# A change to a kernel

A Trainium2 kernel in Tile. Each change is traced through the code before it is run; then its result is given, and at the end why.

## The inputs

From the reference program:

~~~python
D_MODEL = 1024
BATCH = 1
SEQ = 256
DEPTH = 2
MEM_LEN = 256
CHUNK = 64
Q_BLOCK = 128
ROPE_THETA = 10000.0
EPS = 1e-6
NEG_BIG = -1e30
DIFF_HEADS = 8
DIFF_HD = 64
DIFF_VD = 2 * DIFF_HD
DIFF_W = DIFF_HEADS * DIFF_VD
LRU_W = D_MODEL
LRU_BLOCKS = 8
LRU_BW = LRU_W // LRU_BLOCKS
CONV_W = 4
RG_C = 8.0
XATTN_HEADS = 4
XATTN_HD = D_MODEL // XATTN_HEADS
XATTN_W = XATTN_HEADS * XATTN_HD
N_BRANCH = 3
D_FF = 4 * D_MODEL
IN_SPLITS = (
    2 * DIFF_HEADS * DIFF_HD,
    2 * DIFF_HEADS * DIFF_HD,
    DIFF_W,
    LRU_W,
    LRU_W,
    XATTN_W,
    N_BRANCH * D_MODEL,
)
N_IN = sum(IN_SPLITS)
kernel_name = 'hybrid_diffattn_rglru_memxattn_gated'
_drawn_inputs = setup_inputs
def setup_inputs(seed: int = 0) -> dict:
    key = jax.random.key(seed)
    ks = iter(jax.random.split(key, 40))
    f32 = jnp.float32
    def nrm(shape, scale):
        return jax.random.normal(next(ks), shape, f32) * scale
    def gain(shape):
        return 1.0 + 0.05 * jax.random.normal(next(ks), shape, f32)
    x = jax.random.normal(next(ks), (BATCH, SEQ, D_MODEL), f32)
    mem = jax.random.normal(next(ks), (BATCH, MEM_LEN, D_MODEL), f32)
    u = jax.random.uniform(next(ks), (DEPTH, LRU_W), f32, minval=0.9, maxval=0.999)
    a0 = u ** (1.0 / RG_C)
    rg_lambda = jnp.log(a0) - jnp.log1p(-a0)
    return {
        'x': x,
        'mem': mem,
        'norm_mix_pre': gain((DEPTH, D_MODEL)),
        'norm_mix_post': gain((DEPTH, D_MODEL)),
        'norm_mlp_pre': gain((DEPTH, D_MODEL)),
        'norm_mlp_post': gain((DEPTH, D_MODEL)),
        'norm_mem': gain((DEPTH, D_MODEL)),
        'w_in': nrm((DEPTH, D_MODEL, N_IN), D_MODEL ** -0.5),
        'b_gate': nrm((DEPTH, N_BRANCH, D_MODEL), 0.1),
        'lambda_q1': nrm((DEPTH, DIFF_HD), 0.1),
        'lambda_k1': nrm((DEPTH, DIFF_HD), 0.1),
        'lambda_q2': nrm((DEPTH, DIFF_HD), 0.1),
        'lambda_k2': nrm((DEPTH, DIFF_HD), 0.1),
        'diff_subln': gain((DEPTH, DIFF_VD)),
        'conv_w': nrm((DEPTH, CONV_W, LRU_W), CONV_W ** -0.5),
        'conv_b': nrm((DEPTH, LRU_W), 0.02),
        'rg_wa': nrm((DEPTH, LRU_BLOCKS, LRU_BW, LRU_BW), LRU_BW ** -0.5),
        'rg_ba': nrm((DEPTH, LRU_W), 0.1),
        'rg_wi': nrm((DEPTH, LRU_BLOCKS, LRU_BW, LRU_BW), LRU_BW ** -0.5),
        'rg_bi': nrm((DEPTH, LRU_W), 0.1),
        'rg_lambda': rg_lambda,
        'w_kv_mem': nrm((DEPTH, D_MODEL, 2 * XATTN_W), D_MODEL ** -0.5),
        'w_proj_attn': nrm((DEPTH, DIFF_W, D_MODEL), DIFF_W ** -0.5),
        'w_proj_lru': nrm((DEPTH, LRU_W, D_MODEL), LRU_W ** -0.5),
        'w_proj_mem': nrm((DEPTH, XATTN_W, D_MODEL), XATTN_W ** -0.5),
        'w_out': nrm((DEPTH, D_MODEL, D_MODEL), D_MODEL ** -0.5),
        'w_mlp_up': nrm((DEPTH, D_MODEL, D_FF), D_MODEL ** -0.5),
        'w_mlp_down': nrm((DEPTH, D_FF, D_MODEL), D_FF ** -0.5),
    }
def setup_inputs(seed=0):
    import zlib
    import numpy as np
    out = dict(_drawn_inputs(seed))
    spreads = {}
    factors = {'norm_mem': 6.607,
     'lambda_k1': 13.75,
     'rg_ba': 28.264,
     'rg_bi': 13.903,
     'diff_subln': 5.463,
     'conv_b': 4.204,
     'lambda_q2': 8.0,
     'lambda_k2': 8.0,
     'rg_wa': 2.879}
    for name, (base, spread) in spreads.items():
        noise = np.random.default_rng([zlib.crc32(name.encode()), seed]).standard_normal(out[name].shape)
        drawn = base * np.exp(spread * noise) if base else spread * noise
        out[name] = __import__('jax').numpy.asarray(drawn.astype(out[name].dtype))
    for name, factor in factors.items():
        out[name] = (out[name] * factor).astype(out[name].dtype)
    return out
~~~

## The kernel

This version passes the check below. Lines that stand in the diff are not repeated here, as marked.

~~~python
import math
from contextlib import ExitStack
import concourse.bass as bass
import concourse.tile as tile
from concourse import mybir
from concourse._compat import with_exitstack
from concourse.masks import make_identity
F32 = mybir.dt.float32
F32R = mybir.dt.float32r
I32 = mybir.dt.int32
AF = mybir.ActivationFunctionType
ALU = mybir.AluOpType
AX = mybir.AxisListType
DEPTH = 2
D = 1024
S = 256
HEADS = 8
XH = 4
EPS = 1e-6
NEG_BIG = -1e30
# ... lines 21 to 34 stand in the diff
        for j in range(4):
            out += [("g%d" % b, j), (pj, j)]
    out += [("wo", j) for j in range(4)]
    return out
def kv_plan(l):
    return [("mk", j) for j in range(4)] + [("mv", j) for j in range(4)]
def full_plan():
    out = []
    for l in range(DEPTH):
        out += [(l,) + c for c in layer_plan(l)]
        if l + 1 < DEPTH:
            out += [(l + 1,) + c for c in kv_plan(l + 1)[:4]]
        out += [(l, "up", j) for j in range(16)]
        out += [(l, "dn", j) for j in range(16)]
        if l + 1 < DEPTH:
            out += [(l + 1,) + c for c in kv_plan(l + 1)[4:]]
    return out
@with_exitstack
def trunk(ctx, tc, x_in, mem_in, w_in, par_in, lamv_in, post_in, rope_in, out):
    nc = tc.nc
# ... lines 55 to 62 stand in the diff
    ps_sc = ctx.enter_context(tc.tile_pool(name="pssc", bufs=1, space=bass.MemoryType.PSUM))
    ps_at = ctx.enter_context(tc.tile_pool(name="psat", bufs=2, space=bass.MemoryType.PSUM))
    def a8(name, dt=F32):
        return p_a8.tile([128, 2048], dt, tag="a8", name=name)
    def f8(t):
        return t.rearrange("p (k n) -> p k n", k=8)
    def tmp(name, dt=F32):
        return p_tmp.tile([128, 512], dt, tag="tmp", name=name)
    def sm(name, n):
        return p_sm.tile([128, n], F32, tag="sm_" + name, name=name)
    def sc():
        return ps_sc.tile([128, 1024], F32, tag="sc", name="sc")
    def acc():
        return ps_acc.tile([128, 512], F32, tag="acc", name="acc")
    def at():
# ... lines 78 to 90 stand in the diff
        t = a8("mem%d" % l)
        for i in range(2):
            nc.sync.dma_start(out=t[:, i * 1024:(i + 1) * 1024], in_=mem_in[i * 128:(i + 1) * 128, :])
        mem_t[l] = t
    load_mem(0)
    xt = const.tile([128, 2, 1024], F32, name="xt")
    for i in range(2):
        nc.sync.dma_start(out=xt[:, i, :], in_=x_in[i * 128:(i + 1) * 128, :])
    plan = full_plan()
    state = {"dma": 0, "split": 0, "use": 0}
    raw_t, hl_t = {}, {}
    def issue_dma(i):
        if plan[i][1] == "rg":
            t = a8("rgw")
        else:
# ... lines 106 to 143 stand in the diff
            dve.tensor_tensor(lo, src, hi.bitcast(F32), op=ALU.subtract)
# ... lines 145 to 169 stand in the diff
        a = sm("na", n)
        dve.tensor_scalar(v, ss, mul, EPS, op0=ALU.mult, op1=ALU.add)
        dve.tensor_scalar(y.bitcast(I32), v.bitcast(I32), 1, None, op0=ALU.logical_shift_right)
        dve.tensor_scalar(y.bitcast(I32), y.bitcast(I32), -1, 0x5F3759DF, op0=ALU.mult, op1=ALU.add)
        for _ in range(3):
            dve.tensor_tensor(a, y, y, op=ALU.mult)
# ... lines 176 to 226 stand in the diff
        dve.tensor_scalar(nba, par[:, :, P_BA, :], -1.0, None, op0=ALU.mult)
        dve.tensor_scalar(hbi, par[:, :, P_BI, :], 0.5, None, op0=ALU.mult)
        dve.tensor_scalar(hbg, par[:, :, P_BG:P_BG + 3, :], 0.5, None, op0=ALU.mult)
        lm = par[:, :, P_LAM, :]
        e = sm("spe", npar).rearrange("p (l k) -> p l k", l=DEPTH)
        s = sm("sps", npar).rearrange("p (l k) -> p l k", l=DEPTH)
        q = sm("spq", npar).rearrange("p (l k) -> p l k", l=DEPTH)
        o = sm("spo", npar).rearrange("p (l k) -> p l k", l=DEPTH)
        act.activation(out=e, in_=lm, func=AF.Abs)
        act.activation(out=e, in_=e, func=AF.Exp, scale=-1.0)
        dve.tensor_scalar(s, e, 2.0, None, op0=ALU.add)
        dve.reciprocal(s, s)
        dve.tensor_tensor(s, s, e, op=ALU.mult)
        dve.tensor_tensor(q, s, s, op=ALU.mult)
        dve.tensor_scalar(o, q, 1.0 / 13, 1.0 / 11, op0=ALU.mult, op1=ALU.add)
        for d in (9, 7, 5, 3, 1):
            dve.tensor_tensor(o, o, q, op=ALU.mult)
            dve.tensor_scalar(o, o, 1.0 / d, None, op0=ALU.add)
        dve.tensor_tensor(o, o, s, op=ALU.mult)
# ... lines 246 to 252 stand in the diff
        act.activation(out=sv, in_=sv, func=AF.Exp)
        for l in range(DEPTH):
            li = 0.8 - 0.6 * math.exp(-0.3 * l)
            dve.tensor_tensor(lam[:, l:l + 1], sv[:, 2 * l:2 * l + 1], sv[:, 2 * l + 1:2 * l + 2], op=ALU.subtract)
# ... lines 257 to 273 stand in the diff
        mh, ml = mhat.pop(l)
# ... lines 275 to 286 stand in the diff
        kh, kl = (f8(t) for t in kmem.pop(l))
        vh, vl = (t.rearrange("p (t n) -> p t n", t=2) for t in vmem.pop(l))
        yh, yl = ym
        for h in range(XH):
            ps = at()
            for t in range(2):
                o = ps[:, t * 256:(t + 1) * 256]
                ts = slice(t * 128, (t + 1) * 128)
                n = 0
                for k in (2 * h, 2 * h + 1):
                    for a, b in ((qh, kh), (qh, kl), (ql, kh)):
                        pe.matmul(o, a[:, k, ts], b[:, k, :], start=(n == 0), stop=(n == 5))
                        n += 1
            nm = sm("xnm", 2)
            dve.tensor_reduce(nm, ps.rearrange("p (t n) -> p t n", t=2), axis=AX.X, op=ALU.max, negate=True)
            e = tmp("xe")
            s = sm("xs", 2)
            for t in range(2):
                act.activation(out=e[:, t * 256:(t + 1) * 256], in_=ps[:, t * 256:(t + 1) * 256], func=AF.Exp,
                               bias=nm[:, t:t + 1], accum_out=s[:, t:t + 1])
            r = sm("xr", 2)
            dve.reciprocal(r, s)
            for t in range(2):
                dve.tensor_scalar(e[:, t * 256:(t + 1) * 256], e[:, t * 256:(t + 1) * 256], r[:, t:t + 1], None,
                                  op0=ALU.mult)
            yield
            pt = at()
            for m in range(2):
                for t in range(2):
                    pe.transpose(pt[:, m * 256 + t * 128:m * 256 + (t + 1) * 128],
                                 e[:, t * 256 + m * 128:t * 256 + (m + 1) * 128], ident)
            ph, pl = tmp("xph", F32R), tmp("xpl", F32R)
            split_to(ph, pl, pt)
            yield
            po = at()
            for i in range(2):
                o = po[:, i * 256:(i + 1) * 256]
                fs = slice((2 * h + i) * 128, (2 * h + i + 1) * 128)
                n = 0
                for m in range(2):
                    ms = slice(m * 256, (m + 1) * 256)
                    for a, b in ((vh, ph), (vh, pl), (vl, ph)):
                        pe.matmul(o, a[:, m, fs], b[:, ms], start=(n == 0), stop=(n == 5))
                        n += 1
            sl = slice(h * 512, (h + 1) * 512)
            split_to(yh[:, sl], yl[:, sl], po)
            yield
    def conv(l, j, ps, xc):
        for i in range(2):
            f = 2 * j + i
            o = f8(xc)[:, f, :]
            z = ps[:, i * 256:(i + 1) * 256]
            cw = [par[:, l, P_CONV + c, f:f + 1] for c in range(4)]
            act.activation(out=o, in_=z, func=AF.Identity, scale=cw[3], bias=par[:, l, P_CB, f:f + 1])
            for c in (2, 1, 0):
                d = 3 - c
# ... lines 343 to 369 stand in the diff
            for i in range(2):
                f = 2 * j + i
                pe.matmul(pi[:, i * 256:(i + 1) * 256], wv[:, 1, f, :], xv[:, f, :], start=True, stop=True)
            for i in range(2):
# ... lines 374 to 393 stand in the diff
        yield
        yh, yl = yl_
        for j in range(4):
            sl = slice(j * 512, (j + 1) * 512)
            dve.scalar_tensor_tensor(xc[:, sl], xc[:, sl], 0.5, g2[:, sl], op0=ALU.mult, op1=ALU.mult)
            split_to(yh[:, sl], yl[:, sl], xc[:, sl])
            yield
    def rope_T(which, n, t, ps, dst):
        cs = rope[:, t, 2 * which, :].unsqueeze(1).to_broadcast([128, 8, 64])
        sn = rope[:, t, 2 * which + 1, :]
        z = ps.rearrange("p (g d) -> p g d", g=8)
        m1, m2 = tmp("rp1"), tmp("rp2")
        v1, v2 = (m.rearrange("p (g d) -> p g d", g=8) for m in (m1, m2))
        dve.tensor_tensor(v1, z, cs, op=ALU.mult)
        dve.tensor_tensor(v2[:, :, 0:32], z[:, :, 32:64], sn[:, 0:32].unsqueeze(1).to_broadcast([128, 8, 32]), op=ALU.mult)
        dve.tensor_tensor(v2[:, :, 32:64], z[:, :, 0:32], sn[:, 32:64].unsqueeze(1).to_broadcast([128, 8, 32]), op=ALU.mult)
        dve.tensor_tensor(m1, m1, m2, op=ALU.add)
        pt = at()
        for i in range(4):
            pe.transpose(pt[:, i * 128:(i + 1) * 128], m1[:, i * 128:(i + 1) * 128], ident)
        act.copy(f8(dst)[:, 4 * n:4 * n + 4, t * 128:(t + 1) * 128], pt.rearrange("p (h t) -> p h t", h=4))
    def attn(l, qT, kT, va, ya):
        qv, kv = f8(qT), f8(kT)
        vv = va.rearrange("p (t n) -> p t n", t=2)
        yh, yl = (f8(t) for t in ya)
        for g in range(2):
            pts = []
            for h in range(4 * g, 4 * g + 4):
                pb = []
                ps = sc().rearrange("p (c n) -> p c n", c=2)
                for b in range(2):
                    nk = 128 * (b + 1)
                    sv = ps[:, :, 128 * b:128 * b + nk]
                    for c in range(2):
                        cs = slice(64 * c, 64 * c + 64)
                        pe.matmul(sv[:, c, :], qv[cs, h, b * 128:(b + 1) * 128], kv[cs, h, 0:nk],
                                  start=True, stop=True)
                    dve.memset(sv[0:64, :, nk - 64:nk], NEG_BIG)
                    nm = sm("anm", 2)
                    dve.tensor_reduce(nm, sv, axis=AX.X, op=ALU.max, negate=True)
                    e = tmp("ae")
                    ss = sm("as", 2)
                    for c in range(2):
                        act.activation(out=e[:, c * nk:(c + 1) * nk], in_=sv[:, c, :], func=AF.Exp,
                                       bias=nm[:, c:c + 1], accum_out=ss[:, c:c + 1])
                    r = sm("ar", 2)
                    dve.reciprocal(r, ss)
                    dve.tensor_scalar(e[:, nk:2 * nk], e[:, nk:2 * nk], r[:, 1:2], lam[:, l:l + 1], op0=ALU.mult,
                                      op1=ALU.mult)
                    dve.scalar_tensor_tensor(e[:, 0:nk], e[:, 0:nk], r[:, 0:1], e[:, nk:2 * nk], op0=ALU.mult,
                                             op1=ALU.subtract)
                    pb.append(e)
                    yield
                pt = at()
# ... lines 448 to 454 stand in the diff
            for b in range(2):
                po = at()
                for i in range(4):
                    h = 4 * g + i
                    o = po[:, i * 128:(i + 1) * 128]
                    hs = slice(h * 128, (h + 1) * 128)
                    for m in range(b + 1):
                        c0 = 128 * (b + m)
                        pe.matmul(o, pts[i][:, c0:c0 + 128], vv[:, m, hs], start=(m == 0), stop=(m == b))
                sq = tmp("asq")
                act.activation(out=sq, in_=po, func=AF.Square)
                ss = sm("ass", 4)
                dve.tensor_reduce(ss, sq.rearrange("p (h d) -> p h d", h=4), axis=AX.X, op=ALU.add)
                r = rsqrt(ss, 4, 1.0 / 128)
                o = tmp("ao")
                dve.tensor_tensor(o.rearrange("p (h d) -> p h d", h=4), po.rearrange("p (h d) -> p h d", h=4),
                                  r.unsqueeze(2).to_broadcast([128, 4, 128]), op=ALU.mult)
                yield
                pt = at()
                for i in range(4):
                    pe.transpose(pt[:, i * 128:(i + 1) * 128], o[:, i * 128:(i + 1) * 128], ident)
# ... lines 476 to 483 stand in the diff
    for l in range(DEPTH):
        if l > 0:
            hx = prenorm(xt, par[:, l, P_MIX, :], "h")
            mem_values(l)
# ... lines 488 to 553 stand in the diff
                    dve.scalar_tensor_tensor(th, th, 1.0, ps, op0=ALU.add, op1=ALU.mult)
# ... lines 555 to 599 stand in the diff
    w = np.empty((len(plan), 128, 2048), np.float32)
# ... lines 601 to 607 stand in the diff
        if nm == "rg":
            for c, key in enumerate(("rg_wa", "rg_wi")):
                w[i, :, c * 1024:(c + 1) * 1024] = inp[key][l].transpose(1, 0, 2).reshape(128, 1024)
        elif nm in ("q", "k", "v"):
            w[i] = tok_chunk(inp["w_in"][l], W_IN_COLS[nm] + 512 * (j // 2), 512 * (j % 2))
        elif nm in W_IN_COLS:
            w[i] = feat_chunk(inp["w_in"][l], W_IN_COLS[nm] + 256 * j)
        elif nm == "mk":
            w[i] = feat_chunk(inp["w_kv_mem"][l], 256 * j)
        elif nm == "mv":
            w[i] = tok_chunk(inp["w_kv_mem"][l], 1024 + 512 * (j // 2), 512 * (j % 2))
        elif nm in proj:
            w[i] = feat_chunk(inp[proj[nm]][l], 256 * j)
        else:
            m = inp[tok[nm]][l]
            nk = m.shape[0] // 512
            w[i] = tok_chunk(m, 512 * (j // nk), 512 * (j % nk))
    par = np.empty((128, DEPTH * NVEC * 8 + DEPTH), np.float32)
    for l in range(DEPTH):
        vec = [inp["norm_mix_pre"][l], inp["norm_mlp_pre"][l], inp["norm_mem"][l]]
        vec += [inp["conv_w"][l, c] for c in range(4)]
        vec += [inp["conv_b"][l], inp["rg_ba"][l], inp["rg_bi"][l], inp["rg_lambda"][l]]
        vec += [inp["b_gate"][l, b] for b in range(3)]
        for v, a in enumerate(vec):
            c0 = (l * NVEC + v) * 8
            par[:, c0:c0 + 8] = a.reshape(8, 128).T
        par[:, DEPTH * NVEC * 8 + l] = inp["diff_subln"][l]
    lamv = np.stack([np.stack([inp[k][l] for k in ("lambda_q1", "lambda_q2", "lambda_k1", "lambda_k2")])
                     for l in range(DEPTH)]).astype(np.float32)
    post = np.stack([inp[k][l] for l in range(DEPTH) for k in ("norm_mix_post", "norm_mlp_post")])
    pos = np.arange(S, dtype=np.float32)
    inv = (1.0 / (np.float32(10000.0) ** (np.arange(32, dtype=np.float32) / np.float32(32)))).astype(np.float32)
    ang = (pos[:, None] * inv[None, :]).astype(np.float32)
    c, s = np.cos(ang), np.sin(ang)
    kc, ks = np.concatenate([c, c], 1), np.concatenate([-s, s], 1)
    tab = np.stack([kc * 0.125, ks * 0.125, kc, ks], 1).astype(np.float32)
    rope = np.ascontiguousarray(tab.reshape(2, 128, 4, 64).transpose(1, 0, 2, 3))
    return {
        "x": np.ascontiguousarray(inp["x"][0]),
        "mem": np.ascontiguousarray(inp["mem"][0]),
        "w": w,
        "par": par,
        "lamv": lamv,
        "post": np.ascontiguousarray(post),
        "rope": rope,
    }
def kernel(**inputs):
    import numpy as _np
    import concourse.bacc as _bacc
    import concourse.tile as _tile
    from concourse import mybir as _mybir
    from concourse.bass_utils import run_bass_kernel_spmd as _run
    arrays = pack(_np, {k: _np.asarray(v) for k, v in inputs.items()})
    nc = _bacc.Bacc("TRN2", target_bir_lowering=False, num_devices=1)
    args, feed = [], {}
    for name, a in arrays.items():
        feed["in_" + name] = a
        args.append(nc.dram_tensor("in_" + name, a.shape, _mybir.dt.from_np(a.dtype), kind="ExternalInput").ap())
    args.append(nc.dram_tensor("out_0", (S, D), F32, kind="ExternalOutput").ap())
    with _tile.TileContext(nc) as tc:
        trunk(tc, *args)
    r = _run(nc, [feed], core_ids=[0])
    return r.results[0]["out_0"].reshape(1, S, D)
~~~

## The check

Each version is built for the chip and then run in the instruction-level simulator with its race detector on. The run must end, and the outputs must be finite and agree with the reference within bounds. A version can fail by a data race, a semaphore race, a deadlock, NaN or inf, wrong values, a read of memory that it has not written, or a refusal by the build. The simulator fills memory that was never written with NaN and refuses most reads of bytes that still belong to an earlier tile. Tile gives a tile its slot at its first write; tiles of one tag take their slots in the order in which the code first writes them, while other ready work may be reordered; a deadlock over slots is found when the kernel is built.

## Change 1, to the kernel above

~~~diff
--- before.py
+++ after.py
@@ -21,14 +21,15 @@
 RG_C = 8.0
 P_MIX, P_MLP, P_MEM, P_CONV, P_CB, P_BA, P_BI, P_LAM, P_BG = 0, 1, 2, 3, 7, 8, 9, 10, 11
 NVEC = 14
+AHEAD = 4
 def layer_plan(l):
     out = []
     if l == 0:
         out += kv_plan(0)
     out += [("xq", j) for j in range(4)]
     out += [("x", j) for j in range(4)]
+    out += [("rg", 0)]
     out += [("y", j) for j in range(4)]
-    out += [("rg", 0)]
     for nm in "qkv":
         out += [(nm, j) for j in range(4)]
     for b, pj in ((2, "pm"), (1, "pl"), (0, "pa")):
@@ -55,8 +56,8 @@
     act, dve, pe, pool = nc.scalar, nc.vector, nc.tensor, nc.gpsimd
     const = ctx.enter_context(tc.tile_pool(name="const", bufs=1))
     p_raw = ctx.enter_context(tc.tile_pool(name="raw", bufs=3))
-    p_hl = ctx.enter_context(tc.tile_pool(name="hl", bufs=2))
-    p_a8 = ctx.enter_context(tc.tile_pool(name="a8", bufs=14))
+    p_hl = ctx.enter_context(tc.tile_pool(name="hl", bufs=5))
+    p_a8 = ctx.enter_context(tc.tile_pool(name="a8", bufs=13))
     p_tmp = ctx.enter_context(tc.tile_pool(name="tmp", bufs=6))
     p_sm = ctx.enter_context(tc.tile_pool(name="sm", bufs=4))
     ps_acc = ctx.enter_context(tc.tile_pool(name="psacc", bufs=4, space=bass.MemoryType.PSUM))
@@ -78,13 +79,15 @@
         return ps_at.tile([128, 512], F32, tag="at", name="at")
     ident = const.tile([128, 128], F32, name="ident")
     make_identity(nc, ident)
+    ones = const.tile([128, 128], F32, name="ones")
+    dve.memset(ones, 1.0)
     par = const.tile([128, DEPTH, NVEC, 8], F32, name="par")
     act.dma_start(out=par, in_=par_in[:, 0:DEPTH * NVEC * 8].rearrange("p (l v k) -> p l v k", l=DEPTH, v=NVEC))
     subln = const.tile([128, DEPTH], F32, name="subln")
     act.dma_start(out=subln, in_=par_in[:, DEPTH * NVEC * 8:DEPTH * NVEC * 8 + DEPTH])
     rope = const.tile([128, 2, 4, 64], F32, name="rope")
     act.dma_start(out=rope, in_=rope_in)
-    lamv = const.tile([128, DEPTH, 4, 64], F32, name="lamv")
+    lamv = tmp("lamv").rearrange("p (l c d) -> p l c d", l=DEPTH, c=4)
     act.dma_start(out=lamv, in_=lamv_in.partition_broadcast(128))
     mem_t = {}
     def load_mem(l):
@@ -106,38 +109,39 @@
             t = p_raw.tile([128, 2048], F32, tag="raw", name="raw")
         nc.sync.dma_start(out=t, in_=w_in[i])
         raw_t[i] = t
-    def issue_split(i):
+    def issue_split(u):
+        i, half = divmod(u, 2)
         if plan[i][1] == "rg":
-            hl_t[i] = raw_t.pop(i)
+            hl_t[u] = raw_t[i]
             return
-        r = raw_t.pop(i)
-        h = p_hl.tile([128, 2048], F32R, tag="wh", name="wh")
-        lo = p_hl.tile([128, 2048], F32R, tag="wl", name="wl")
+        r = raw_t[i][:, half * 1024:(half + 1) * 1024]
+        h = p_hl.tile([128, 1024], F32R, tag="wh", name="wh")
+        lo = p_hl.tile([128, 1024], F32R, tag="wl", name="wl")
         act.copy(h, r)
         dve.tensor_tensor(lo, r, h.bitcast(F32), op=ALU.subtract)
-        hl_t[i] = (h, lo)
-    def weights(l, name, j):
-        i = state["use"]
-        assert plan[i] == (l, name, j), (plan[i], (l, name, j))
+        hl_t[u] = (h, lo)
+    def weights(l, name, j, half):
+        u = state["use"]
+        i = u // 2
+        assert plan[i] == (l, name, j) and u % 2 == half, (plan[i], (l, name, j, half))
         while state["dma"] < min(i + 4, len(plan)):
             issue_dma(state["dma"])
             state["dma"] += 1
-        while state["split"] < min(i + 2, len(plan)):
+        while state["split"] < min(u + AHEAD, 2 * len(plan)):
             issue_split(state["split"])
             state["split"] += 1
         state["use"] += 1
-        return hl_t.pop(i)
-    side = []
-    def pump(n):
-        while n > 0 and side:
+        return hl_t.pop(u)
+    def pump(q, n):
+        while n > 0 and q:
             try:
-                next(side[0])
+                next(q[0])
                 n -= 1
             except StopIteration:
-                side.pop(0)
-    def flush():
-        while side:
-            pump(1)
+                q.pop(0)
+    def flush(q):
+        while q:
+            pump(q, 1)
     def split_to(hi, lo, src, scale=None):
         if scale is None:
             act.copy(hi, src)
@@ -145,25 +149,25 @@
         else:
             act.activation(out=hi, in_=src, func=AF.Copy, scale=scale)
             dve.scalar_tensor_tensor(lo, src, scale, hi.bitcast(F32), op0=ALU.mult, op1=ALU.subtract)
-    def mm_feat(ps, w, a):
-        wh, wl = (f8(t) for t in w)
+    def mm_feat(ps, key, a):
         ah, al = (f8(t) for t in a)
         for j in range(2):
+            wh, wl = (f8(t) for t in weights(*key, j))
             o = ps[:, j * 256:(j + 1) * 256]
             for k in range(8):
-                sl = slice(j * 128, (j + 1) * 128)
-                pe.matmul(o, wh[:, k, sl], ah[:, k, :], start=(k == 0), stop=False)
-                pe.matmul(o, wh[:, k, sl], al[:, k, :], start=False, stop=False)
-                pe.matmul(o, wl[:, k, sl], ah[:, k, :], start=False, stop=(k == 7))
-    def mm_tok(pss, w, a_of, first, last):
-        wh, wl = (t.rearrange("p (k n) -> p k n", k=4) for t in w)
-        for t in range(2):
-            for k in range(4):
-                ah, al = a_of(k)
+                pe.matmul(o, wh[:, k, :], ah[:, k, :], start=(k == 0), stop=False)
+                pe.matmul(o, wh[:, k, :], al[:, k, :], start=False, stop=False)
+                pe.matmul(o, wl[:, k, :], ah[:, k, :], start=False, stop=(k == 7))
+    def mm_tok(pss, key, a_of, first, last):
+        for half in range(2):
+            wh, wl = (t.rearrange("p (k n) -> p k n", k=2) for t in weights(*key, half))
+            for t in range(2):
                 sl = slice(t * 128, (t + 1) * 128)
-                pe.matmul(pss[t], ah[:, sl], wh[:, k, :], start=(first and k == 0), stop=False)
-                pe.matmul(pss[t], ah[:, sl], wl[:, k, :], start=False, stop=False)
-                pe.matmul(pss[t], al[:, sl], wh[:, k, :], start=False, stop=(last and k == 3))
+                for k in range(2):
+                    ah, al = a_of(2 * half + k)
+                    pe.matmul(pss[t], ah[:, sl], wh[:, k, :], start=(first and half == 0 and k == 0), stop=False)
+                    pe.matmul(pss[t], ah[:, sl], wl[:, k, :], start=False, stop=False)
+                    pe.matmul(pss[t], al[:, sl], wh[:, k, :], start=False, stop=(last and half == 1 and k == 1))
     def rsqrt(ss, n, mul):
         v = sm("nv", n)
         y = sm("ny", n)
@@ -176,51 +180,67 @@
             dve.scalar_tensor_tensor(a, a, -0.5, v, op0=ALU.mult, op1=ALU.mult)
             dve.scalar_tensor_tensor(y, a, 1.5, y, op0=ALU.add, op1=ALU.mult)
         return y
-    def prenorm(src, gain, name):
+    def transposed(src, gain, name):
         h = a8(name + "h", F32R)
         lo = a8(name + "l", F32R)
-        hat = a8(name + "x").rearrange("p (t n) -> p t n", t=2)
-        ss = sm("ss", 2)
-        for t in range(2):
-            act.activation(out=hat[:, t, :], in_=src[:, t, :], func=AF.Square, accum_out=ss[:, t:t + 1])
-        r = rsqrt(ss, 2, 1.0 / D)
-        for t in range(2):
-            if t == 0:
-                dve.tensor_scalar(hat[:, t, :], src[:, t, :], r[:, t:t + 1], None, op0=ALU.mult)
-            else:
-                act.activation(out=hat[:, t, :], in_=src[:, t, :], func=AF.Copy, scale=r[:, t:t + 1])
         for j in range(4):
             ps = at()
             for i in range(2):
                 for t in range(2):
                     f = 2 * j + i
-                    pe.transpose(ps[:, i * 256 + t * 128:i * 256 + (t + 1) * 128], hat[:, t, f * 128:(f + 1) * 128], ident)
+                    pe.transpose(ps[:, i * 256 + t * 128:i * 256 + (t + 1) * 128], src[:, t, f * 128:(f + 1) * 128], ident)
             for i in range(2):
                 f = 2 * j + i
                 split_to(f8(h)[:, f, :], f8(lo)[:, f, :], ps[:, i * 256:(i + 1) * 256], gain[:, f:f + 1])
         return h, lo
-    def postnorm(l, which, banks):
+    def rms(src, junk):
+        ss = sm("ss", 2)
+        for t in range(2):
+            act.activation(out=junk[:, t, :], in_=src[:, t, :], func=AF.Square, accum_out=ss[:, t:t + 1])
+        return rsqrt(ss, 2, 1.0 / D)
+    def prenorm(src, gain, name):
+        hat = a8(name + "x").rearrange("p (t n) -> p t n", t=2)
+        r = rms(src, hat)
+        dve.tensor_scalar(hat[:, 0, :], src[:, 0, :], r[:, 0:1], None, op0=ALU.mult)
+        act.activation(out=hat[:, 1, :], in_=src[:, 1, :], func=AF.Copy, scale=r[:, 1:2])
+        return transposed(hat, gain, name)
+    def row_of(r, row):
+        ps = at()
+        for t in range(2):
+            dg = p_sm.tile([128, 128], F32, tag="diag", name="diag", bufs=1)
+            dve.tensor_scalar(dg, ident, r[:, t:t + 1], None, op0=ALU.mult)
+            pe.matmul(ps[:, t * 128:(t + 1) * 128], ones, dg, start=True, stop=True)
+        act.copy(row, ps[:, 0:256])
+    def rows2(row):
+        return row.unsqueeze(1).to_broadcast([128, 2, 256])
+    def two(ap):
+        return ap.rearrange("p (i n) -> p i n", i=2)
+    def post_begin(l, which):
         gb = a8("gb")[:, 0:1024]
         act.dma_start(out=gb, in_=post_in[2 * l + which].partition_broadcast(128))
-        ss4 = sm("ss4", 4)
-        for n in range(2):
-            for t in range(2):
-                j = tmp("junk")
-                act.activation(out=j, in_=banks[n][t], func=AF.Square, accum_out=ss4[:, 2 * n + t:2 * n + t + 1])
+        return gb, sm("ss4", 4), a8("yg").rearrange("p (n t m) -> p n t m", n=2, t=2)
+    def post_half(st, n, pss):
+        gb, ss4, yg = st
+        for t in range(2):
+            j = tmp("junk")
+            act.activation(out=j, in_=pss[t], func=AF.Square, accum_out=ss4[:, 2 * n + t:2 * n + t + 1])
+            dve.tensor_tensor(yg[:, n, t, :], pss[t], gb[:, n * 512:(n + 1) * 512], op=ALU.mult)
+    def post_end(st):
+        gb, ss4, yg = st
         ss = sm("ssp", 2)
         dve.tensor_tensor(ss, ss4[:, 0:2], ss4[:, 2:4], op=ALU.add)
         r = rsqrt(ss, 2, 1.0 / D)
-        for t in range(2):
-            for n in range(2):
+        for n in range(2):
+            for t in range(2):
                 sl = slice(n * 512, (n + 1) * 512)
-                y = tmp("pn")
-                dve.scalar_tensor_tensor(y, banks[n][t], r[:, t:t + 1], gb[:, sl], op0=ALU.mult, op1=ALU.mult)
-                dve.tensor_tensor(xt[:, t, sl], xt[:, t, sl], y, op=ALU.add)
+                dve.scalar_tensor_tensor(xt[:, t, sl], yg[:, n, t, :], r[:, t:t + 1], xt[:, t, sl], op0=ALU.mult,
+                                         op1=ALU.add)
     npar = DEPTH * 8
     nba = const.tile([128, DEPTH, 8], F32, name="nba")
     hbi = const.tile([128, DEPTH, 8], F32, name="hbi")
     hbg = const.tile([128, DEPTH, 3, 8], F32, name="hbg")
     csp = const.tile([128, DEPTH, 8], F32, name="csp")
+    ncsp = const.tile([128, DEPTH, 8], F32, name="ncsp")
     sgain = const.tile([128, DEPTH], F32, name="sgain")
     lam = const.tile([128, DEPTH], F32, name="lam")
     def params():
@@ -246,7 +266,8 @@
         dve.tensor_scalar(e, lm, -1.0, 0.0, op0=ALU.mult, op1=ALU.max)
         dve.scalar_tensor_tensor(o, o, 2.0, e, op0=ALU.mult, op1=ALU.add)
         dve.tensor_scalar(csp, o, RG_C, None, op0=ALU.mult)
-        pr = const.tile([128, DEPTH, 2, 64], F32, name="lampr")
+        dve.tensor_scalar(ncsp, o, -RG_C, None, op0=ALU.mult)
+        pr = tmp("lampr")[:, 0:DEPTH * 128].rearrange("p (l c d) -> p l c d", l=DEPTH, c=2)
         dve.tensor_tensor(pr, lamv[:, :, 0:2, :], lamv[:, :, 2:4, :], op=ALU.mult)
         sv = sm("lams", DEPTH * 2)
         dve.tensor_reduce(sv, pr.rearrange("p l c d -> p (l c) d"), axis=AX.X, op=ALU.add)
@@ -257,17 +278,22 @@
             dve.tensor_scalar(lam[:, l:l + 1], lam[:, l:l + 1], li, None, op0=ALU.add)
             dve.tensor_scalar(sgain[:, l:l + 1], subln[:, l:l + 1], 1.0 - li, None, op0=ALU.mult)
     kmem, vmem, mhat = {}, {}, {}
-    def mem_norm(l):
-        mhat[l] = prenorm(mem_t.pop(l).rearrange("p (t n) -> p t n", t=2), par[:, l, P_MEM, :], "mh")
+    mrow = const.tile([128, 256], F32, name="mrow")
+    mr = const.tile([128, 2], F32, name="mr")
+    def mem_rms():
+        dve.tensor_copy(mr, rms(mem_t[0].rearrange("p (t n) -> p t n", t=2), a8("mj").rearrange("p (t n) -> p t n", t=2)))
+        row_of(mr, mrow)
+    def mem_transposed(l):
+        mhat[l] = transposed(mem_t[l].rearrange("p (t n) -> p t n", t=2), par[:, l, P_MEM, :], "mh")
     def mem_keys(l):
         kh, kl = a8("kh", F32R), a8("kl", F32R)
         for j in range(4):
-            w = weights(l, "mk", j)
             ps = acc()
-            mm_feat(ps, w, mhat[l])
+            mm_feat(ps, (l, "mk", j), mhat[l])
             sl = slice(j * 512, (j + 1) * 512)
-            split_to(kh[:, sl], kl[:, sl], ps)
-            pump(2)
+            k = tmp("k")
+            dve.tensor_tensor(two(k), two(ps), rows2(mrow), op=ALU.mult)
+            split_to(kh[:, sl], kl[:, sl], k)
         kmem[l] = (kh, kl)
     def mem_values(l):
         vh, vl = (a8(n, F32R) for n in ("vh", "vl"))
@@ -275,12 +301,10 @@
         for n in range(2):
             pss = [acc(), acc()]
             for c in range(2):
-                w = weights(l, "mv", 2 * n + c)
-                mm_tok(pss, w, lambda k: (f8(mh)[:, 4 * c + k, :], f8(ml)[:, 4 * c + k, :]), c == 0, c == 1)
-                pump(2)
+                mm_tok(pss, (l, "mv", 2 * n + c), lambda k: (f8(mh)[:, 4 * c + k, :], f8(ml)[:, 4 * c + k, :]), c == 0, c == 1)
             for t in range(2):
                 sl = slice(t * 1024 + n * 512, t * 1024 + (n + 1) * 512)
-                split_to(vh[:, sl], vl[:, sl], pss[t])
+                split_to(vh[:, sl], vl[:, sl], pss[t], mr[:, t:t + 1])
         vmem[l] = (vh, vl)
     def xattn(l, xq, ym):
         qh, ql = (f8(t) for t in xq)
@@ -343,27 +367,28 @@
                 dve.scalar_tensor_tensor(o[:, d:], z[:, 0:S - d], cw[c], o[:, d:], op0=ALU.mult, op1=ALU.add)
     def gelu2(ps, g):
         q = tmp("gq")
-        act.activation(out=q, in_=ps, func=AF.Square)
-        dve.tensor_scalar(q, q, 0.044715, 1.0, op0=ALU.mult, op1=ALU.add)
-        dve.tensor_tensor(q, q, ps, op=ALU.mult)
+        act.activation(out=q, in_=ps, func=AF.Square, scale=math.sqrt(0.044715))
+        dve.scalar_tensor_tensor(q, q, 1.0, ps, op0=ALU.add, op1=ALU.mult)
         act.activation(out=q, in_=q, func=AF.Tanh, scale=math.sqrt(2.0 / math.pi))
         dve.scalar_tensor_tensor(g, q, 1.0, ps, op0=ALU.add, op1=ALU.mult)
     def lru(l, xc, rgw, g2, yl_):
         wv = rgw.rearrange("p (c n d) -> p c n d", c=2, n=8)
         xv = f8(xc)
-        ev, av, tv = a8("lE"), a8("lA"), a8("lT")
+        av, tv = a8("lA"), a8("lT")
         for j in range(4):
             sl = slice(j * 512, (j + 1) * 512)
-            e, a, ti, xs = ev[:, sl], av[:, sl], tv[:, sl], xc[:, sl]
+            a, ti, xs = av[:, sl], tv[:, sl], xc[:, sl]
+            e = tmp("lE")
             pr = at()
             for i in range(2):
                 f = 2 * j + i
                 pe.matmul(pr[:, i * 256:(i + 1) * 256], wv[:, 0, f, :], xv[:, f, :], start=True, stop=True)
             for i in range(2):
                 f = 2 * j + i
-                act.activation(out=f8(ev)[:, f, :], in_=pr[:, i * 256:(i + 1) * 256], func=AF.Exp, scale=-1.0,
-                               bias=nba[:, l, f:f + 1])
-            dve.tensor_scalar(e, e, 1.0, None, op0=ALU.add)
+                act.activation(out=e[:, i * 256:(i + 1) * 256], in_=pr[:, i * 256:(i + 1) * 256], func=AF.Exp,
+                               scale=-1.0, bias=nba[:, l, f:f + 1])
+            act.add(e, e, 1.0)
+            yield
             dve.reciprocal(e, e)
             yield
             pi = at()
@@ -374,20 +399,22 @@
                 f = 2 * j + i
                 act.activation(out=f8(tv)[:, f, :], in_=pi[:, i * 256:(i + 1) * 256], func=AF.Tanh, scale=0.5,
                                bias=hbi[:, l, f:f + 1])
-                dve.tensor_scalar(f8(ev)[:, f, :], f8(ev)[:, f, :], csp[:, l, f:f + 1], None, op0=ALU.mult)
             dve.scalar_tensor_tensor(ti, ti, 1.0, xs, op0=ALU.add, op1=ALU.mult)
             yield
-            act.activation(out=a, in_=e, func=AF.Exp, scale=-1.0)
-            act.activation(out=e, in_=e, func=AF.Tanh)
+            for i in range(2):
+                f = 2 * j + i
+                ei = e[:, i * 256:(i + 1) * 256]
+                act.activation(out=f8(av)[:, f, :], in_=ei, func=AF.Exp, scale=ncsp[:, l, f:f + 1])
+                act.activation(out=ei, in_=ei, func=AF.Tanh, scale=csp[:, l, f:f + 1])
             q = tmp("lq")
-            dve.tensor_tensor(q, a, a, op=ALU.mult)
-            dve.scalar_tensor_tensor(e, q, 1.0, e, op0=ALU.add, op1=ALU.mult)
-            yield
-        act.activation(out=ev, in_=ev, func=AF.Sqrt, scale=0.25)
+            act.activation(out=q, in_=a, func=AF.Square)
+            dve.scalar_tensor_tensor(xs, q, 1.0, e, op0=ALU.add, op1=ALU.mult)
+            yield
+        act.activation(out=xc, in_=xc, func=AF.Sqrt, scale=0.25)
         yield
         for j in range(4):
             sl = slice(j * 512, (j + 1) * 512)
-            dve.tensor_tensor(tv[:, sl], tv[:, sl], ev[:, sl], op=ALU.mult)
+            dve.tensor_tensor(tv[:, sl], tv[:, sl], xc[:, sl], op=ALU.mult)
         dve.memset(f8(av)[:, :, 0:1], 0.0)
         yield
         dve.tensor_tensor_scan(xc, av, tv, 0.0, op0=ALU.mult, op1=ALU.add)
@@ -448,7 +475,7 @@
                 pe.transpose(pt[:, 0:128], pb[0][:, 0:128], ident)
                 pe.transpose(pt[:, 128:256], pb[1][:, 0:128], ident)
                 pe.transpose(pt[:, 256:384], pb[1][:, 128:256], ident)
-                p = p_tmp.tile([128, 384], F32, tag="pT", name="pT")
+                p = p_tmp.tile([128, 384], F32, tag="pT", name="pT", bufs=5)
                 act.copy(p, pt[:, 0:384])
                 pts.append(p)
                 yield
@@ -476,8 +503,9 @@
                 split_to(yh[:, 4 * g:4 * g + 4, b * 128:(b + 1) * 128], yl[:, 4 * g:4 * g + 4, b * 128:(b + 1) * 128],
                          pt.rearrange("p (h t) -> p h t", h=4), sgain[:, l:l + 1])
                 yield
+    mem_transposed(0)
+    mem_rms()
     params()
-    mem_norm(0)
     mem_keys(0)
     hx = prenorm(xt, par[:, 0, P_MIX, :], "h")
     mem_values(0)
@@ -488,66 +516,64 @@
         hh, hl = hx
         xq = (a8("xqh", F32R), a8("xql", F32R))
         for j in range(4):
-            w = weights(l, "xq", j)
             ps = acc()
-            mm_feat(ps, w, hx)
+            mm_feat(ps, (l, "xq", j), hx)
             sl = slice(j * 512, (j + 1) * 512)
             split_to(xq[0][:, sl], xq[1][:, sl], ps, (D // XH) ** -0.5)
-        ym = (a8("ymh", F32R), a8("yml", F32R))
-        side.append(xattn(l, xq, ym))
+        ym = xq
+        s_x = [xattn(l, xq, ym)]
         xc = a8("xc")
         for j in range(4):
-            w = weights(l, "x", j)
             ps = acc()
-            mm_feat(ps, w, hx)
+            mm_feat(ps, (l, "x", j), hx)
             conv(l, j, ps, xc)
-            pump(2)
+            pump(s_x, 1)
+        weights(l, "rg", 0, 0)
+        rgw = weights(l, "rg", 0, 1)
         g2 = a8("g2")
-        for j in range(4):
-            w = weights(l, "y", j)
+        ylr = (a8("ylh", F32R), a8("yll", F32R))
+        s_lru = [lru(l, xc, rgw, g2, ylr)]
+        for j in range(4):
             ps = acc()
-            mm_feat(ps, w, hx)
+            mm_feat(ps, (l, "y", j), hx)
             gelu2(ps, g2[:, j * 512:(j + 1) * 512])
-            pump(2)
-        flush()
-        rgw = weights(l, "rg", 0)
-        ylr = (a8("ylh", F32R), a8("yll", F32R))
-        side.append(lru(l, xc, rgw, g2, ylr))
+            pump(s_x, 2)
+            pump(s_lru, 2)
+        flush(s_x)
         qT, kT, va = a8("qT"), a8("kT"), a8("va")
         for which, nm in enumerate("qkv"):
             for n in range(2):
                 pss = [acc(), acc()]
                 for c in range(2):
-                    w = weights(l, nm, 2 * n + c)
-                    mm_tok(pss, w, lambda k: (f8(hh)[:, 4 * c + k, :], f8(hl)[:, 4 * c + k, :]), c == 0, c == 1)
-                    pump(2)
+                    mm_tok(pss, (l, nm, 2 * n + c), lambda k: (f8(hh)[:, 4 * c + k, :], f8(hl)[:, 4 * c + k, :]), c == 0, c == 1)
+                    pump(s_lru, 1)
                 for t in range(2):
                     if nm == "v":
                         act.copy(va[:, t * 1024 + n * 512:t * 1024 + (n + 1) * 512], pss[t])
                     else:
                         rope_T(which, n, t, pss[t], (qT, kT)[which])
-        flush()
         ya = (a8("yah", F32R), a8("yal", F32R))
-        side.append(attn(l, qT, kT, va, ya))
+        s_a = [attn(l, qT, kT, va, ya)]
         mg = a8("mg")
-        mh, ml = a8("mgh", F32R), a8("mgl", F32R)
         for b, pj, yb in ((2, "pm", ym), (1, "pl", ylr), (0, "pa", ya)):
+            if b == 1:
+                flush(s_lru)
             if b == 0:
-                flush()
+                flush(s_a)
+                mh, ml = a8("mgh", F32R), a8("mgl", F32R)
             for j in range(4):
                 sl = slice(j * 512, (j + 1) * 512)
-                w = weights(l, "g%d" % b, j)
                 ps = acc()
-                mm_feat(ps, w, hx)
+                mm_feat(ps, (l, "g%d" % b, j), hx)
                 th = tmp("th")
                 for i in range(2):
                     f = 2 * j + i
                     act.activation(out=th[:, i * 256:(i + 1) * 256], in_=ps[:, i * 256:(i + 1) * 256], func=AF.Tanh,
                                    scale=0.5, bias=hbg[:, l, b, f:f + 1])
-                pump(2)
-                w = weights(l, pj, j)
+                pump(s_lru, 1)
+                pump(s_a, 2)
                 ps = acc()
-                mm_feat(ps, w, yb)
+                mm_feat(ps, (l, pj, j), yb)
                 if b == 2:
                     dve.scalar_tensor_tensor(mg[:, sl], th, 1.0, ps, op0=ALU.add, op1=ALU.mult)
                 else:
@@ -555,45 +581,46 @@
                     dve.tensor_tensor(mg[:, sl], mg[:, sl], th, op=ALU.add)
                 if b == 0:
                     split_to(mh[:, sl], ml[:, sl], mg[:, sl], 0.5)
-                pump(2)
-        banks = []
+                pump(s_lru, 1)
+                pump(s_a, 2)
+        st = post_begin(l, 0)
         for n in range(2):
             pss = [acc(), acc()]
             for c in range(2):
-                w = weights(l, "wo", 2 * n + c)
-                mm_tok(pss, w, lambda k: (f8(mh)[:, 4 * c + k, :], f8(ml)[:, 4 * c + k, :]), c == 0, c == 1)
-            banks.append(pss)
+                mm_tok(pss, (l, "wo", 2 * n + c), lambda k: (f8(mh)[:, 4 * c + k, :], f8(ml)[:, 4 * c + k, :]), c == 0, c == 1)
+            post_half(st, n, pss)
+        post_end(st)
+        hx = transposed(xt, par[:, l, P_MLP, :], "h")
+        hrow = p_sm.tile([128, 256], F32, tag="hrow", name="hrow", bufs=1)
+        row_of(rms(xt, a8("xj").rearrange("p (t n) -> p t n", t=2)), hrow)
         if l + 1 < DEPTH:
             load_mem(l + 1)
-            mem_norm(l + 1)
-        postnorm(l, 0, banks)
-        hx = prenorm(xt, par[:, l, P_MLP, :], "h")
-        if l + 1 < DEPTH:
+            mem_transposed(l + 1)
             mem_keys(l + 1)
         sqs = [(a8("sqh", F32R), a8("sql", F32R)) for _ in range(4)]
         for j in range(16):
-            w = weights(l, "up", j)
             ps = acc()
-            mm_feat(ps, w, hx)
+            mm_feat(ps, (l, "up", j), hx)
             r = tmp("r")
-            act.activation(out=r, in_=ps, func=AF.Relu)
-            dve.scalar_tensor_tensor(r, ps, 0.0, r, op0=ALU.max, op1=ALU.mult)
+            dve.scalar_tensor_tensor(two(r), two(ps), 0.0, rows2(hrow), op0=ALU.max, op1=ALU.mult)
+            act.activation(out=r, in_=r, func=AF.Square)
             sl = slice((j % 4) * 512, (j % 4 + 1) * 512)
             split_to(sqs[j // 4][0][:, sl], sqs[j // 4][1][:, sl], r)
-        banks = []
+        st = post_begin(l, 1)
         for n in range(2):
             pss = [acc(), acc()]
             for c in range(8):
-                w = weights(l, "dn", 8 * n + c)
                 def a_of(k):
                     f = 4 * c + k
                     h, lo = sqs[f // 8]
                     return f8(h)[:, f % 8, :], f8(lo)[:, f % 8, :]
-                mm_tok(pss, w, a_of, c == 0, c == 7)
-            banks.append(pss)
-        postnorm(l, 1, banks)
-    for t in range(2):
-        nc.sync.dma_start(out=out[t * 128:(t + 1) * 128, :], in_=xt[:, t, :])
+                mm_tok(pss, (l, "dn", 8 * n + c), a_of, c == 0, c == 7)
+            post_half(st, n, pss)
+        post_end(st)
+    for n in range(2):
+        for t in range(2):
+            sl = slice(n * 512, (n + 1) * 512)
+            nc.sync.dma_start(out=out[t * 128:(t + 1) * 128, sl], in_=xt[:, t, sl])
 W_IN_COLS = {"q": 0, "k": 1024, "v": 2048, "x": 3072, "y": 4096, "xq": 5120, "g0": 6144, "g1": 7168, "g2": 8192}
 def pack(np, inp):
     plan = full_plan()
@@ -601,7 +628,7 @@
     proj = {"pm": "w_proj_mem", "pl": "w_proj_lru", "pa": "w_proj_attn", "up": "w_mlp_up"}
     tok = {"wo": "w_out", "dn": "w_mlp_down"}
     def feat_chunk(m, c0):
-        return m[:, c0:c0 + 256].reshape(8, 128, 256).transpose(1, 0, 2).reshape(128, 2048)
+        return m[:, c0:c0 + 256].reshape(8, 128, 2, 128).transpose(1, 2, 0, 3).reshape(128, 2048)
     def tok_chunk(m, c0, k0):
         return m[k0:k0 + 512, c0:c0 + 512].reshape(4, 128, 512).transpose(1, 0, 2).reshape(128, 2048)
     for i, (l, nm, j) in enumerate(plan):
~~~

### Trace

1. Hunks in order.
- `AHEAD = 4`; `rg` moves before `y` in the plan.
- Pools: `hl` 2 to 5, `a8` 14 to 13; new `ones`; `lamv` becomes a `tmp` tile.
- Weights are split in 1024-wide halves; `pump` and `flush` take a queue.
- `mm_feat`, `mm_tok` fetch per half.
- `prenorm` is cut into `transposed`, `rms`; new `row_of`, `post_begin/half/end`; `ncsp`; `lampr` in `tmp`.
- Memory norm is applied after the matmul through `mrow`, `mr`.
- `gelu2` and `lru` are rewritten; `e` is a `tmp` tile, `xc` is reused.
- `pT` gets `bufs=5`; main loop: `ym = xq`, three queues, `hrow`; output DMAs in four pieces.
- `feat_chunk` layout.

2. SBUF, bytes per partition. `raw` 3×8192 = 24576. `hl` 2 tags×5×4096 = 40960 (was 32768). `a8` 13×8192 = 106496 (was 114688). `tmp` 6×2048 = 12288, `pT` 5×1536 = 7680 (was 9216). `const` loses `lamv` 2048 and `lampr` 1024 and gains `ones` 512, `mrow` 1024 and two small tiles; `diag` adds 512, `hrow` 1024. Net: +8192 −8192 −1536 −3072 +3072 plus about 100, so below the passing total.

3. Layouts. `feat_chunk` yields (p, half, k, 128), so half j viewed by `f8` is [128, 8, 128], and `wh[:, k, :]` is column block j. `tok_chunk` is (p, k=4, 512); a half holds k = 2·half and 2·half+1, matching `a_of(2 * half + k)`. In `mm_tok` the two `pss[t]` are separate `acc()` tiles; `start` falls on half 0, k 0 of each, and the Trainium skill, PSUM — Partial Sum Buffer, says such a start clears only the bank holding that output.

4. Prefetch slots. At unit u, units u..u+3 hold `wh`/`wl` slots, 4 of 5; unit u+3 takes the slot of u−2, whose matmuls are already written. `issue_dma(i+3)` takes the `raw` slot of chunk i, released by the split of unit 2i+1, written at u = 2i−2. Both waits point backwards. `weights(l, "rg", 0, 0)` and `(…, 1)` consume both units, so the assert stays aligned.

5. Is `lamv` in `tmp` recycled early? `tmp` order at start: `lamv`, `lampr`, four `k`. That is 6 of 6; the seventh tile waits on `lamv`, whose reader in `params()` depends only on its DMA.

6. Does `ym = xq` clobber queries? Head h writes `yh[:, h*512:(h+1)*512]`, blocks 2h and 2h+1, after its own score matmuls read `a[:, k, ts]` for those k. Later heads read other blocks. `xattn` has 12 yields: 4 in the x loop, 8 in the y loop, and `flush(s_x)` finds nothing left.

7. `lru` order against `g2`. Yields: 4 per j gives 16; then sqrt (17), `tv` product (18), scan (19), four output steps (20–23). The y loop pumps 8, the qkv loop 12, so step 20 first reads `g2[:, 0:512]` long after all four `gelu2` calls. `xs` is overwritten by `scalar_tensor_tensor(xs, q, 1.0, e…)` only after both matmuls of that j and the `ti` product have read it; other j use other blocks. Steps 21–23 are pumped before `flush(s_lru)` and `pl`.

8. `tmp` slots across interleaving. Y trip 0: `gq`, `xe`(h1 already read by its transposes), `xph`, `xpl`, `lE`. Trip 1: `gq`, `xe`, `xph`, `xpl`, then `lq`: `lE` is still held, with 5 tiles after it, of which `gq` and `xe` are released by earlier-written readers. In qkv, `lE` of j=2 spans `rp1`, `rp2` twice, each released inside `rope_T`. In the gate loop `th` is held across two `attn` steps, with `pb` holding two `ae`: at most `th`, two `ae`, `asq`, `ao`, 5 of 6. `pT`: four are held per group, the fifth starts group 1 after group 0's matmuls are written.

9. `a8` count, 13 slots, layer 0. At the y loop: `kh kl vh vl hh hl xqh xql xc rgw g2 lA lT` = 13. Exactly full. `mem0`, `mh`, `ml`, `mj`, `hx` scratch are all released by earlier-written instructions (`mem_t[0]` is last read in `mem_rms`). The `rgw` DMA is issued at chunk `x1`, with 9 held. At `qT`'s first write, `xattn` is done, freeing 4: 9 + `qT` = 10, + `kT` = 11. `rgw` goes at step 15, `lA` and `lT` at step 19, so 8, + `va`, `ylh`, `yll` = 11. Gate loop: `yah`, `yal` first written at attn step 13, when `xc`, `g2` are released (step 23) and `mg` is held: `hh hl xqh xql qT kT va ylh yll mg yah yal` = 12. At b = 0 `mgh`, `mgl` arrive after `xq`, `ylr`, `qT kT va` have left. MLP: `hh hl` 2, `mh ml` 2, `kh kl` 2, `sqs` 8 would be 14, but `sqs[3]` is first written at j = 12 and `hh hl` are read until j = 15: 14 tiles at j = 12?

10. Recount of step 9's last line. `mem_keys` reads `mhat[l]`, and `mem_values(l)` pops and reads `mh`, `ml` only at the top of the next layer: `if l > 0: hx = prenorm(…); mem_values(l)`. The plan puts `kv_plan(l + 1)[4:]` after the `dn` chunks. So during layer 0's `up` loop the tiles held are: `hh`, `hl` (read by every `mm_feat(ps, (l, "up", j), hx)` to j = 15), `mhh`, `mhl` (until layer 1's `mem_values`), `kh`, `kl` (until layer 1's `xattn`), and `sqh`/`sql` pairs, last read in the `dn` loop. Six fixed, plus 2 at j = 0, 4 at j = 4, 6 at j = 8: 12. At j = 12 `sqs[3][0]` takes slot 13 and `sqs[3][1]` needs a fourteenth. This matches the passing constant `bufs=14`, which was exactly this peak.

11. Can any slot free before `sql` of group 3 is written? `hh`, `hl` free once the matmuls of j = 13, 14, 15 have run. `acc` has 4 slots, so j = 12..15 all get banks without waiting on `sql`; `r` for j = 12..15 uses 4 of 6 `tmp` slots. The weight splits for j = 13..15 need ScalarE and VectorE, under tags `wh`/`wl`, which the blocked `a8` write does not order, and ready work may be reordered past it. So the scheduler can hold the `lo` write of j = 12, run j = 13..15, release `hh`, and give that slot to `sql`. `gb` and `yg` follow in tag order: `gb` takes `hl`'s slot, 13 held again; `yg` needs one more.

12. `yg` is first written in `post_half(st, 0, …)`: `dve.tensor_tensor(yg[:, n, t, :], pss[t], gb…)`. Held then: `mhh mhl kh kl`, 8 `sqs`, `gb` = 13. `gb` frees only after the `yg` writes. `sqs[0]` frees after the n = 1 matmuls of c = 0, 1, which use the other two `acc` slots and need only weights. Those can run while the n = 0 banks stay held, so `sqs[0]` is released and `yg` gets a slot. No cycle.

13. Values. `mrow`, `mr` do not depend on l, since `mem_in` is the same and gains enter in `transposed`. `relu(ps)·hrow` then Square equals the old form as r > 0. `ncsp`, `csp` as scales reproduce exp(−c·r) and tanh(c·r). `act.add(e, e, 1.0)` may see inf from Exp only as the old `tensor_scalar` did; logits near −88 need |`rg_ba`| (spread 2.8) far beyond range. Each new VectorE op has one PSUM input.

14. Weighing. No unwritten read or wrong index was found. The riskiest places are the `a8` shortfalls at `up` j = 12 and at `yg`; both close when later matmuls release `hh` and `sqs[0]`, provided ready work is moved ahead. A slot deadlock at build is the possible fault; a pass is the forecast.

Verdict before the run: it passes the check (chance of passing: 62 in 100).

### Result

The version passed the check.

## Why change 1 passed

A near version deadlocked:

~~~text
DeadlockException: Deadlock detected!
Tile g2_970 (needed by I-1304, InstTensorScalarPtr from kernel.py::373) is waiting for a slot of tag 'a8' of pool 'a8' (bufs=13); all of that tag's slots are held by hh_511, hl_512, kh_218, kl_219, lA_1037, lE_1036, lT_1038, rgw_768, vh_549, vl_550, xc_699, xqh_973, xql_974.
Tile acc_1586 (needed by I-1594, InstMatmult from kernel.py::168) is waiting for a slot of tag 'acc' (without tag= or offset=, a tile's tag is its name) of pool 'psacc' (bufs=4); all of that tag's slots are held by acc_1241, acc_1331, acc_1410, acc_1490.
[cut]
~~~

From that version to this one (the hunks that bear on the fault; 4 others are left out):

~~~diff
--- before.py
+++ after.py
@@ -375,8 +375,9 @@
         wv = rgw.rearrange("p (c n d) -> p c n d", c=2, n=8)
         xv = f8(xc)
-        ev, av, tv = a8("lE"), a8("lA"), a8("lT")
+        av, tv = a8("lA"), a8("lT")
         for j in range(4):
             sl = slice(j * 512, (j + 1) * 512)
-            e, a, ti, xs = ev[:, sl], av[:, sl], tv[:, sl], xc[:, sl]
+            a, ti, xs = av[:, sl], tv[:, sl], xc[:, sl]
+            e = tmp("lE")
             pr = at()
             for i in range(2):
@@ -385,6 +386,6 @@
             for i in range(2):
                 f = 2 * j + i
-                act.activation(out=f8(ev)[:, f, :], in_=pr[:, i * 256:(i + 1) * 256], func=AF.Exp, scale=-1.0,
-                               bias=nba[:, l, f:f + 1])
+                act.activation(out=e[:, i * 256:(i + 1) * 256], in_=pr[:, i * 256:(i + 1) * 256], func=AF.Exp,
+                               scale=-1.0, bias=nba[:, l, f:f + 1])
             act.add(e, e, 1.0)
             yield
@@ -403,16 +404,16 @@
             for i in range(2):
                 f = 2 * j + i
-                act.activation(out=f8(av)[:, f, :], in_=f8(ev)[:, f, :], func=AF.Exp, scale=ncsp[:, l, f:f + 1])
-                act.activation(out=f8(ev)[:, f, :], in_=f8(ev)[:, f, :], func=AF.Tanh, scale=csp[:, l, f:f + 1])
-            yield
+                ei = e[:, i * 256:(i + 1) * 256]
+                act.activation(out=f8(av)[:, f, :], in_=ei, func=AF.Exp, scale=ncsp[:, l, f:f + 1])
+                act.activation(out=ei, in_=ei, func=AF.Tanh, scale=csp[:, l, f:f + 1])
             q = tmp("lq")
             act.activation(out=q, in_=a, func=AF.Square)
-            dve.scalar_tensor_tensor(e, q, 1.0, e, op0=ALU.add, op1=ALU.mult)
-            yield
-        act.activation(out=ev, in_=ev, func=AF.Sqrt, scale=0.25)
+            dve.scalar_tensor_tensor(xs, q, 1.0, e, op0=ALU.add, op1=ALU.mult)
+            yield
+        act.activation(out=xc, in_=xc, func=AF.Sqrt, scale=0.25)
         yield
         for j in range(4):
             sl = slice(j * 512, (j + 1) * 512)
-            dve.tensor_tensor(tv[:, sl], tv[:, sl], ev[:, sl], op=ALU.mult)
+            dve.tensor_tensor(tv[:, sl], tv[:, sl], xc[:, sl], op=ALU.mult)
         dve.memset(f8(av)[:, :, 0:1], 0.0)
         yield
@@ -514,4 +515,12 @@
             mem_values(l)
         hh, hl = hx
+        xq = (a8("xqh", F32R), a8("xql", F32R))
+        for j in range(4):
+            ps = acc()
+            mm_feat(ps, (l, "xq", j), hx)
+            sl = slice(j * 512, (j + 1) * 512)
+            split_to(xq[0][:, sl], xq[1][:, sl], ps, (D // XH) ** -0.5)
+        ym = xq
+        s_x = [xattn(l, xq, ym)]
         xc = a8("xc")
         for j in range(4):
@@ -524,19 +534,11 @@
         ylr = (a8("ylh", F32R), a8("yll", F32R))
         s_lru = [lru(l, xc, rgw, g2, ylr)]
-        xq = (a8("xqh", F32R), a8("xql", F32R))
-        for j in range(4):
-            ps = acc()
-            mm_feat(ps, (l, "xq", j), hx)
-            sl = slice(j * 512, (j + 1) * 512)
-            split_to(xq[0][:, sl], xq[1][:, sl], ps, (D // XH) ** -0.5)
-            pump(s_lru, 1)
-        ym = (a8("ymh", F32R), a8("yml", F32R))
-        s_x = [xattn(l, xq, ym)]
         for j in range(4):
             ps = acc()
             mm_feat(ps, (l, "y", j), hx)
             gelu2(ps, g2[:, j * 512:(j + 1) * 512])
-            pump(s_lru, 1)
-            pump(s_x, 1)
+            pump(s_x, 2)
+            pump(s_lru, 2)
+        flush(s_x)
         qT, kT, va = a8("qT"), a8("kT"), a8("va")
         for which, nm in enumerate("qkv"):
~~~

The rule comes from the check's text and the message: a tile gets its slot at its first write, in tag order, and the build deadlocks if no holder can be released first.

The place the message points to is the y loop under `a8` `bufs=13`. It holds `kh kl vh vl hh hl xqh xql xc rgw g2 lA lT`, exactly 13. `e = tmp("lE")`, with the product parked in `xs`, keeps `lE` out of the pool. `ym = xq` lets `xattn` finish without new `a8` slots.

The near version had `a8("lE")` and pumped `s_lru` four times before the first `gelu2`. The message lists 13 holders, `lE_1036` among them, so `g2_970` is the fourteenth. Nothing frees, likely because `ymh` and `yml` queue behind `g2` and stall `xattn`. The four held `acc` tiles are likely the y results waiting on `g2`. Either edit alone: not run.

Layer 0's MLP overshoots by one twice, at `sqs[3][1]` and at `yg`. Later matmuls need no `a8` slot, so they run ahead and release `hh`, then `sqs[0]`. The simulator pass settles nothing about the chip.

The trace in hindsight. Step 9's y-loop count, 13 of 13, and steps 11–12 decided it.

False words, all harmless:
- Step 4, "Both waits point backwards": at u = 0 the DMA of chunk 3 is written before the splits of chunk 0 that free its `raw` slot.
- Step 9, "first written at attn step 13": step 13 ends after `ao`; `split_to` writes `yah` in step 14.
- Step 9, "so 8, + `va`": `va` is first written after `lru` step 18, before the scan, making 11; then 9, then 11.
- Step 13, "Each new VectorE op has one PSUM input": at most one; `scalar_tensor_tensor(xs, q, 1.0, e…)` and the op in `post_end` have none.

Steps 11–12 rested on the scheduler moving ready work ahead; the pass settles that doubt.

To carry over. When a change lowers a pool's `bufs` and interleaves generators, count that tag's live tiles at each first write in pumped order. Where the count exceeds `bufs`, name a holder whose last reader can run without a later tile of the same tag.
